# A change to a kernel

A Trainium2 kernel in Tile for eight cores. Each change is traced through the code before it is run; then its result is given, and at the end why.

## The inputs

From the reference program:

~~~python
D_MODEL = 1024
BATCH = 1
SEQ = 1024
DEPTH = 2
GRID_W = 64
CTX_LEN = 256
RET_HEADS = 4
RET_DK = 64
RET_DV = 64
RET_CHUNK = 128
MLA_HEADS = 8
MLA_Q_RANK = 256
MLA_KV_RANK = 128
MLA_NOPE = 64
MLA_ROPE = 32
MLA_DV = 64
MLA_QBLOCK = 128
WIN_Q_HEADS = 4
WIN_KV_HEADS = 2
WIN_DH = 64
WINDOW = 128
WIN_BLOCK = 128
N_EXPERTS = 16
EXPERT_FF = 768
CAPACITY_FACTOR = 2
ROPE_BASE = 10000.0
NORM_EPS = 1e-6
GN_EPS = 1e-5
NEG_INF = -1e30
IN_SPLITS = (RET_HEADS * RET_DK, RET_HEADS * RET_DK, RET_HEADS * RET_DV, RET_HEADS * RET_DV,
             MLA_Q_RANK, MLA_KV_RANK, MLA_ROPE,
             WIN_Q_HEADS * WIN_DH, WIN_KV_HEADS * WIN_DH, WIN_KV_HEADS * WIN_DH)
IN_COLS = sum(IN_SPLITS)
kernel_name = 'hybrid_ret_mla_swa_ec_diffusion'
_drawn_inputs = setup_float32
def setup_float32(seed: int = 0) -> dict:
    key = jax.random.key(0)
    ks = iter(jax.random.split(key, 32))
    def nrm(shape, scale):
        return jax.random.normal(next(ks), shape, jnp.float32) * scale
    L, D = DEPTH, D_MODEL
    sched = -5.0 - jnp.arange(RET_HEADS, dtype=jnp.float32)
    return {
        'x': nrm((BATCH, SEQ, D), 1.0),
        'c': nrm((BATCH, D), 1.0),
        'ctx': nrm((BATCH, CTX_LEN, D), 1.0),
        'c_ctx': nrm((D,), 1.0),
        'norm1_g': 1.0 + nrm((L, D), 0.05),
        'norm2_g': 1.0 + nrm((L, D), 0.05),
        'ada_w': nrm((L, D, 6 * D), 0.5 * D ** -0.5),
        'ada_b': nrm((L, 6 * D), 0.02),
        'w_in': nrm((L, D, IN_COLS), D ** -0.5),
        'ret_decay_f': sched + nrm((L, RET_HEADS), 0.1),
        'ret_decay_b': sched + nrm((L, RET_HEADS), 0.1),
        'mla_qnorm_g': 1.0 + nrm((L, MLA_Q_RANK), 0.05),
        'mla_kvnorm_g': 1.0 + nrm((L, MLA_KV_RANK), 0.05),
        'mla_w_uq': nrm((L, MLA_Q_RANK, MLA_HEADS, MLA_NOPE + MLA_ROPE), MLA_Q_RANK ** -0.5),
        'mla_w_uk': nrm((L, MLA_KV_RANK, MLA_HEADS, MLA_NOPE), MLA_KV_RANK ** -0.5),
        'mla_w_uv': nrm((L, MLA_KV_RANK, MLA_HEADS, MLA_DV), MLA_KV_RANK ** -0.5),
        'win_sink': nrm((L, WIN_Q_HEADS), 0.5),
        'w_out': nrm((L, D, D), D ** -0.5),
        'router_w': nrm((L, D, N_EXPERTS), D ** -0.5),
        'exp_w_gate': nrm((L, N_EXPERTS, D, EXPERT_FF), D ** -0.5),
        'exp_w_up': nrm((L, N_EXPERTS, D, EXPERT_FF), D ** -0.5),
        'exp_w_down': nrm((L, N_EXPERTS, EXPERT_FF, D), EXPERT_FF ** -0.5),
        'final_g': 1.0 + nrm((D,), 0.05),
    }
def setup_float32(seed=0):
    import zlib
    import numpy as np
    out = dict(_drawn_inputs(seed))
    spreads = {}
    factors = {'norm1_g': 3.59,
     'norm2_g': 3.289,
     'mla_qnorm_g': 8.0,
     'mla_kvnorm_g': 8.0,
     'win_sink': 8.0}
    for name, (base, spread) in spreads.items():
        noise = np.random.default_rng([zlib.crc32(name.encode()), seed]).standard_normal(out[name].shape)
        drawn = base * np.exp(spread * noise) if base else spread * noise
        out[name] = __import__('jax').numpy.asarray(drawn.astype(out[name].dtype))
    for name, factor in factors.items():
        out[name] = (out[name] * factor).astype(out[name].dtype)
    return out
def setup_inputs():
    return {k: jnp.asarray(v).astype(jnp.bfloat16) for k, v in setup_float32(0).items()}
~~~

## The kernel

This version passes the check below. Parts that the changes do not touch are left out, as marked.

~~~python
from contextlib import ExitStack
import ml_dtypes
import numpy as np
import concourse.bass as bass
from concourse import mybir
F32, F16, BF = mybir.dt.float32, mybir.dt.float16, mybir.dt.bfloat16
AF, AL, AX = mybir.ActivationFunctionType, mybir.AluOpType, mybir.AxisListType
GROUPS = [list(range(8))]
DBG = None
STOP = None
BIG = 1e30
RQ, RK, RV, RG, CQ, CKV, KR, WQ, WK, WV = 0, 256, 512, 768, 1024, 1280, 1408, 1440, 1696, 1824
# ... lines 13 to 21 left out
class _Cols:
    def __init__(self):
        self.parts, self.at, self.n = [], {}, 0
    def add(self, name, arr):
        arr = np.asarray(arr, np.float64).reshape(128, -1)
        self.at[name] = (self.n, arr.shape[1])
        self.parts.append(arr)
        self.n += arr.shape[1]
    def full(self):
        return np.concatenate(self.parts, axis=1)
def _rope_tables(r, dh):
# ... lines 33 to 37 left out
    cos = np.ones((dh, 160))
    sin = np.zeros((dh, 160))
    for s in range(2):
        ang = pos[s][None, :] * inv[:, None]
        for u in range(2):
            rows = slice(s * half + u * q, s * half + (u + 1) * q)
# ... lines 44 to 54 left out
def _tables():
# ... lines 56 to 58 left out
    for r in range(8):
# ... lines 60 to 105 left out
        b.add("ones", np.ones((128, 128)))
# ... lines 107 to 116 left out
        for R in range(8):
            for bb in range(2):
                for e in range(2):
                    selc[R * 4 + bb * 2 + e, bb, e, R * 16:R * 16 + 16] = 1
# ... lines 121 to 127 left out
class _Pinned:
    def __init__(self, tc, engine):
        self.tc, self.engine, self.last = tc, engine, None
    def __getattr__(self, name):
        def call(*a, **k):
            r = getattr(self.engine, name)(*a, **k)
            if self.last is not None:
                self.tc.add_manual_dep(r.ins, self.last.ins.name, mybir.DependencyInfo(
                    mybir.DependencyClass.NoSync, mybir.DependencyReason.DATA), reason="order")
            self.last = r
            return r
        return call
class _Kernel:
    def __init__(self, tc, ins, outs, es):
        self.tc, self.nc, self.ins, self.outs = tc, tc.nc, ins, outs
        self.cp = es.enter_context(tc.sbuf_pool(name="cp", bufs=1))
# ... lines 144 to 146 left out
        self.p1, self.turn = None, 0
# ... lines 148 to 150 left out
    def sb(self, shape, dt, name, pool=None):
        return (pool or self.cp).tile(list(shape), dt, name=name, tag=name)
    def pt(self, dt=F32):
        self.turn += 1
        p, n = (self.p1, "tx") if self.p1 is not None and self.turn % 3 == 0 else (self.p2, "t")
        t = p.tile([128, 512], F32, name=n, tag=n)
        return t[:] if dt is F32 else t[:].bitcast(dt)
    def phase(self, kind):
        self.pes.close()
        self.p1 = None
# ... lines 161 to 164 left out
        elif kind == "i":
            self.pa, self.pc, self.p1 = pool("a", 2), pool("c", 1), pool("tx", 1)
# ... lines 167 to 173 left out
    def mm(self, out, lhsT, rhs, start=True, stop=True):
        return self.pe.matmul(out, lhsT=lhsT, rhs=rhs, start=start, stop=stop)
    def warm(self, n, rhs=None):
        t = self.pt()
        rhs = self.btab[:, 0:512] if rhs is None else rhs
        for _ in range(n):
            self.tc.keep_in_program_order(self.mm(t, self.idb, rhs))
    def tr(self, out, in_, ident):
        n = in_.shape[0]
        self.pe.transpose(out, in_, ident[0:n, 0:n])
    @staticmethod
    def bc(ap, axis, n):
        u = ap.unsqueeze(axis)
        shape = list(u.shape)
        shape[axis] = n
        return u.to_broadcast(shape)
    def rstd(self, out, in_, mult, eps):
        n = out.shape[0]
        self.nc.scalar.activation(out=out, in_=in_, func=AF.Ln, scale=mult, bias=self.tf("eps6" if eps == 1e-6 else "eps5")[0:n, :])
        self.nc.scalar.activation(out=out, in_=out, func=AF.Exp, scale=-0.5)
# ... lines 194 to 199 left out
    def setup(self):
        nc, ins, sb = self.nc, self.ins, self.sb
        V, A, P, S = nc.vector, nc.scalar, nc.gpsimd, nc.sync
# ... lines 203 to 211 left out
        rr = lambda k, pat: ins[k][tuple(slice(None) for _ in ins[k].shape)].rearrange(pat, p=128)
# ... lines 213 to 228 left out
        P.dma_start(out=xr[:], in_=ins["x"][0, :, :])
# ... lines 230 to 235 left out
        P.dma_start(out=vA[:], in_=rr("ada_b", "l (k p) -> (l k) p"))
        P.dma_start(out=vB[0:16, :], in_=rr("norm1_g", "l (k p) -> (l k) p"))
        P.dma_start(out=vB[16:32, :], in_=rr("norm2_g", "l (k p) -> (l k) p"))
        P.dma_start(out=vB[32:40, :], in_=rr("final_g", "(k p) -> k p"))
        P.dma_start(out=vB[40:44, :], in_=rr("mla_qnorm_g", "l (k p) -> (l k) p"))
        P.dma_start(out=vB[44:46, :], in_=ins["mla_kvnorm_g"][:, :])
# ... lines 242 to 248 left out
        self.id16 = sb([128, 128], F16, "id16")
        self.ones = sb([128, 128], F32, "ones")
        P.memset(self.ones[:], 1.0)
        t = self.pt(BF)
        self.tr(t[:, 0:16], vC[:, :], self.idb)
        cc = sb([128, 16], F32, "cc")
        th = sb([128, 16], F32, "th")
        V.tensor_copy(out=cc[:], in_=t[:, 0:16])
        A.activation(out=th[:], in_=cc[:], func=AF.Exp, scale=-1.0)
        V.tensor_scalar(out=th[:], in0=th[:], scalar1=1.0, scalar2=3e38, op0=AL.add, op1=AL.min)
        V.reciprocal(out=th[:], in_=th[:])
        V.tensor_tensor(out=th[:], in0=th[:], in1=cc[:], op=AL.mult)
        self.s4 = sb([128, 8, 4], F16, "s4")
        thv = th[:].rearrange("p (s k) -> p k s", s=2)
        V.tensor_copy(out=self.s4[:, :, 0:2], in_=thv)
        V.tensor_tensor(out=self.s4[:, :, 2:4], in0=thv, in1=self.s4[:, :, 0:2], op=AL.subtract)
        V.tensor_copy(out=self.idf[:], in_=self.idb)
        V.tensor_copy(out=self.id16[:], in_=self.idb)
        self.xT = sb([128, 8, 160], F32, "xT")
        self.xA = sb([128, 8, 160], F32, "xA")
        self.Bf = sb([128, 8, 160], F32, "Bf")
        self.sq = sb([128, 2, 160], F32, "sq")
        self.hh = sb([128, 8, 160], F16, "hh")
# ... lines 272 to 277 stand in the diff
        t = self.bank(BF)
        for k in range(8):
            self.tr(t[:, 128 * k:128 * k + 128], xr[:, 128 * k:128 * k + 128], self.idb)
        t2 = self.bank(BF)
        for k in range(8):
            self.tr(t2[:, 32 * k:32 * k + 32], cr[:, 128 * k:128 * k + 128], self.idb)
        for src, dst, n, s in ((xr, xn, 128, 0), (cr, cn, 32, 1)):
            A.activation(out=dst[:], in_=src[:], func=AF.Square, accum_out=tr_[0:n, s:s + 1])
        row = sb([4, 768], F32, "arow", self.sp)[:]
        mt = sb([48, 4, 128], F32, "modt", self.sp)[:]
        self.ada_rows(0, row)
        t3 = self.pt(BF)
        self.tr(t3[:, 0:96], vA[:, :], self.idb)
        self.adab = sb([128, 96], F32, "adab")
        V.tensor_copy(out=self.adab[:, 0:1], in_=self.s4[:, 0, 2:3])
        V.tensor_copy(out=self.adab[:], in_=t3[:, 0:96])
        t3 = self.pt(BF)
        self.tr(t3[:, 0:46], vB[:, :], self.idb)
        self.cB = sb([128, 46], F32, "cB")
        V.tensor_copy(out=self.cB[:, 0:1], in_=self.s4[:, 0, 2:3])
        V.tensor_copy(out=self.cB[:], in_=t3[:, 0:46])
        self.ada_exchange(0, row, mt)
        for src, dst, n, s in ((xr, xn, 128, 0), (cr, cn, 32, 1)):
            self.rstd(tr_[0:n, s:s + 1], tr_[0:n, s:s + 1], 1.0 / 1024, 1e-6)
# ... lines 302 to 304 left out
        for h in range(2):
# ... lines 306 to 308 left out
            A.copy(out=self.xA[:, 4 * h:4 * h + 4, 0:128], in_=t.rearrange("p (k t) -> p k t", k=4))
# ... lines 310 to 312 left out
        A.copy(out=self.xA[:, :, 128:160], in_=t[:, 0:256].rearrange("p (k t) -> p k t", k=8))
        P.tensor_copy(out=self.w_in[0:48, 0:8, 0], in_=mt[:, 0, 0:8])
        P.tensor_copy(out=self.w_in[0:48, 0:8, WQ], in_=mt[:, 0, 0:8])
        self.ada_finish(0, mt)
        self.warm(14, self.adw[0][:, 7, 0:512])
# ... lines 318 to 325 left out
        stage = self.Bf[:].rearrange("p k n -> p (k n)").bitcast(BF)
# ... lines 327 to 332 left out
        self.rw = sb([128, 8, 16], BF, "rw")
# ... lines 334 to 343 left out
        P.tensor_copy(out=self.iota[:], in_=self.tb("iota"))
        lg = sb([128, 2, 2, 4], F32, "lg")
        A.activation(out=lg[:], in_=dec[:], func=AF.Exp, scale=float(np.log(2.0)))
        A.activation(out=lg[:], in_=lg[:], func=AF.Ln, scale=-1.0, bias=1.0)
        self.lgB = lg
        lgP = sb([128, 2, 2, 2], F32, "lgP")
        lv = lg[:].rearrange("p l d (c g) -> p l d c g", g=2)
# ... lines 351 to 354 left out
        P.tensor_copy(out=self.snk[:], in_=snk[:])
# ... lines 356 to 358 left out
        for n, shape, dt in (("wkt", [128, 2, 4], F32), ("wct", [128, 2, 4], F32), ("cft", [128, 4, 8], F32), ("cct", [128, 4], F32),
                             ("gqt", [128, 2, 2, 128], F16), ("Dt", [128, 4, 128], F32),
                             ("Dct", [128, 4, 2, 32], F32)):
            setattr(self, n, sb(shape, dt, n))
# ... lines 363 to 374 left out
        ins, S = self.ins, self.nc.sync
        S.dma_start(out=self.uq, in_=ins["mla_w_uq"][l].rearrange("(k p) h e -> p k (h e)", p=128))
        S.dma_start(out=self.uk, in_=ins["mla_w_uk"][l].rearrange("r h e -> r (h e)"))
    def load_small(self, l):
        ins, S = self.ins, self.nc.sync
        S.dma_start(out=self.uv[:], in_=ins["mla_w_uv"][l])
        S.dma_start(out=self.rw[:], in_=ins["router_w"][l].rearrange("(k p) e -> p k e", p=128))
    def prep_small(self):
        P, V = self.nc.gpsimd, self.nc.vector
# ... lines 384 to 387 left out
        t = self.pt(BF)
# ... lines 389 to 391 left out
    def ada_rows(self, l, row):
# ... lines 393 to 398 left out
        self.nc.scalar.copy(out=row[:, 512:768], in_=t[1][0:4, 0:256])
    def ada_exchange(self, l, row, mt):
        with self.tc.collective(replica_groups=GROUPS, shared_outs=[mt], sems=1) as cc:
            (recv,) = cc.sems
            inc = cc.remote_dma_broadcast_einops(mt, row, remote_sem=recv, repeat="R s (c f) -> S (R c) s f", sizes={"c": 6})
            cc.wait_inc(recv, inc, acquire=[mt])
    def ada_finish(self, l, mt):
        V = self.nc.vector
        t = self.pt()
# ... lines 408 to 420 left out
    def ss_chunk(self, c, n):
        self.nc.scalar.activation(out=self.sq[:, c % 2, :n], in_=self.xT[:, c, :n], func=AF.Square)
        self.tc.keep_in_program_order(self.mm(self.O[:, 0:n], self.ones[:], self.sq[:, c % 2, :n], start=c == 0, stop=c == 7))
    def norm_end(self, n):
        self.rstd(self.nrs[:, :n], self.O[:, 0:n], 1.0 / 1024, 1e-6)
    def update(self, c, ps, l, j, n):
        V, mod = self.nc.vector, self.mods[l]
        for s, (a, b) in enumerate(((0, 128), (128, n))):
            if a < b:
                V.scalar_tensor_tensor(out=self.xT[:, c, a:b], in0=ps[:, a:b], scalar=mod[:, s, j, c:c + 1],
                                       in1=self.xT[:, c, a:b], op0=AL.mult, op1=AL.add)
    def norm_start(self, c, nxt):
        V, A, P = self.nc.vector, self.nc.scalar, self.nc.gpsimd
        keep = self.tc.keep_in_program_order
        l2, which, n2 = nxt
        if l2 == 2:
            A.activation(out=self.sq[:, c % 2, 0:128], in_=self.xT[:, c, 0:128], func=AF.Square)
            keep(self.mm(self.O[:, 0:1], self.sq[:, c % 2, 0:128], self.ones[:, 0:1], start=c == 0, stop=c == 7))
            V.tensor_scalar(out=self.xA[:, c, 0:128], in0=self.xT[:, c, 0:128], scalar1=self.cB[:, 32 + c:33 + c], scalar2=None, op0=AL.mult)
            if c % 2 == 0:
                self.fin = self.pt()
            self.tr(self.fin[:, 128 * (c % 2):128 * (c % 2) + 128], self.xA[:, c, 0:128], self.idf)
            if c % 2:
                A.copy(out=self.fout[:, 128 * c - 128:128 * c + 128], in_=self.fin[:, 0:256])
            return
        self.ss_chunk(c, n2)
        m2 = self.mods[l2]
        g = m2[:, 0, 3 * which + 1, c:c + 1]
        if c % 2:
            P.tensor_scalar(out=self.xA[:, c, 0:128], in0=self.xT[:, c, 0:128], scalar1=g, scalar2=None, op0=AL.mult)
        else:
            A.activation(out=self.xA[:, c, 0:128], in_=self.xT[:, c, 0:128], func=AF.Copy, scale=g)
# ... lines 453 to 458 stand in the diff
            if a < b:
                P.tensor_copy(out=self.Bf[:, :, a:b], in_=self.bc(self.mods[l][:, s, 3 * which, :], 2, b - a))
    def norm_apply(self, l, which, n, first=False, low=True):
        V, A, P = self.nc.vector, self.nc.scalar, self.nc.gpsimd
        x, mod = self.xA, self.mods[l]
        if first:
            for c in range(8):
                for s, (a, e) in enumerate(((0, 128), (128, n))):
                    g, h = (mod[:, s, 3 * which + j, c:c + 1] for j in (1, 0))
                    if c % 2:
                        A.activation(out=x[:, c, a:e], in_=x[:, c, a:e], func=AF.Identity, scale=g, bias=h)
                    else:
                        V.tensor_scalar(out=x[:, c, a:e], in0=x[:, c, a:e], scalar1=g, scalar2=h, op0=AL.mult, op1=AL.add)
                if c % 4 == 3:
                    q = slice(c - 3, c + 1)
                    A.copy(out=self.hh[:, q, :n], in_=x[:, q, :n])
                    (P if c > 4 else V).tensor_tensor(out=self.hl[:, q, :n], in0=x[:, q, :n], in1=self.hh[:, q, :n], op=AL.subtract)
            return
        for E, a, e in ((V, 0, 3), (V, 3, 6), (P, 6, 8)):
            q = slice(a, e)
            E.tensor_tensor(out=x[:, q, :n], in0=x[:, q, :n], in1=self.bc(self.nrs[:, :n], 1, e - a), op=AL.mult)
            E.tensor_tensor(out=x[:, q, :n] if low else self.hh[:, q, :n], in0=x[:, q, :n], in1=self.Bf[:, q, :n], op=AL.add)
            if low:
                A.copy(out=self.hh[:, q, :n], in_=x[:, q, :n])
        if low:
            for E, a, e in ((V, 0, 3), (V, 3, 6), (P, 6, 8)):
                q = slice(a, e)
                E.tensor_tensor(out=self.hl[:, q, :n], in0=x[:, q, :n], in1=self.hh[:, q, :n], op=AL.subtract)
    def proj(self, specs, n=160):
        w = self.w_in
        for part, h in (("h", self.hh), ("l", self.hl)):
# ... lines 490 to 495 left out
    def proj1(self, out, a, m, lo, n=160):
        for k in range(8):
            self.mm(out, self.w_in[:, k, a:a + m], self.hh[:, k, :n], start=k == 0, stop=k == 7 and not lo)
        if lo:
            for k in range(8):
                self.mm(out, self.w_in[:, k, a:a + m], self.hl[:, k, :n], start=False, stop=k == 7)
    def attention(self, l, pool):
        nc, tc = self.nc, self.tc
        V, A, P = nc.vector, nc.scalar, nc.gpsimd
        sb = lambda shape, dt, name: self.sb(shape, dt, name, pool)
        need = l == 0
        exact = l == 0
        T = 160 if need else 128
# ... lines 509 to 511 left out
        if exact:
            KVH, KRS, KV, KVL, KVT, n1 = 0, 160, 320, 448, 608, 736
            KK, WKL, WV_, WVL, RKC_, ST, n2 = (0, 160), 320, (480, 608), None, (736, 800), 864, 1376
            CKV_, CWV, CRV, CRK, nC = (0, 128), (256, 640), (384, 768), 1024, 1024
            nw = 736
        else:
            KVH, KRS, KV, KVL, KVT, n1 = 0, 160, 320, None, None, 448
            KK, WKL, WV_, RKC_, ST, n2 = (0, 0), None, (160,), None, 288, 800
# ... lines 520 to 523 left out
        pay2 = sb([128, n2], F16, "pay2")
        payc = sb([32, CRK + 256], F16, "payc")
        G1 = sb([128, 8, n1], F16, "G1")
        G2 = sb([128, 8, n2], F16, "G2")
# ... lines 528 to 530 left out
        rqT = sb([128, parts, 2, 160], F16, "rqT")
        pp = sb([128, 3, 1280], F16, "pp")
        ppT = sb([128, 2, 1280], F16, "ppT")
        tmpa = sb([128, 2, 160], F32, "tmpa")
        tmpb = sb([128, 2, 160], F32, "tmpb")
        tmpc = sb([128, 2, 160], F32, "tmpc")
        rs = sb([128, 160], F32, "rs")
        rsq = sb([128, 160], F32, "rsq")
        P.memset(pay1[96:128, KRS:KRS + 160], 0.0)
        qrs = sb([96 if exact else 128, 8, 160], F16, "qrs")
        if not exact:
            P.memset(qrs[:], 0.0)
        arena = {"w": [self.w_in[:].rearrange("p k n -> p (k n)"), 0],
                 "x": [self.xA[:].rearrange("p k n -> p (k n)").bitcast(F16), 0],
                 "h": [self.hh[:].rearrange("p k n -> p (k n)"), 0],
                 "l": [self.hl[:].rearrange("p k n -> p (k n)"), 0]}
        def view(where, n, dt=F16):
            a = arena[where]
            a[1] += n
            return a[0][:, a[1] - n:a[1]].bitcast(dt)
        self.norm_apply(l, 0, 160, first=l == 0, low=exact)
        if l:
            self.load_uq(l)
# ... lines 554 to 559 stand in the diff
        pcq = [b5[2][:, 0:T], b5[3][:, 0:T]]
        self.proj([(pkv, CKV, 128, exact), (pkr, KR, 32, exact)])
        A.activation(out=tmpa[:, 0, :], in_=pkv, func=AF.Square)
        t = self.pt()
        self.mm(t[:, 0:160], self.ones[:], tmpa[:, 0, :])
        self.rstd(rs[:], t[:, 0:160], 1.0 / 128, 1e-6)
        V.tensor_tensor(out=rs[:], in0=pkv, in1=rs[:], op=AL.mult)
        V.tensor_copy(out=pay1[:, KVH:KVH + 160], in_=rs[:])
        if exact:
            V.tensor_tensor(out=pay1[:, KVL:KVL + 160], in0=rs[:], in1=pay1[:, KVH:KVH + 160], op=AL.subtract)
        krp = tmpc[0:32, 0, :]
        A.copy(out=krp, in_=pkr)
        t = self.pt()
        kp = self.perm["krrep"]
        self.mm(t[0:96, 0:160], kp[0:32, 0:96], krp)
        self.mm(t[0:96, 160:320], kp[0:32, 96:192], krp)
        V.tensor_tensor(out=tmpb[0:96, 0, :], in0=t[0:96, 0:160], in1=c32[0:96, :], op=AL.mult)
        V.tensor_tensor(out=tmpb[0:96, 1, :], in0=t[0:96, 160:320], in1=s32[0:96, :], op=AL.mult)
        V.tensor_tensor(out=tmpb[0:96, 0, :], in0=tmpb[0:96, 0, :], in1=tmpb[0:96, 1, :], op=AL.add)
        krs = pay1[0:96, KRS:KRS + 160]
        V.tensor_copy(out=krs, in_=tmpb[0:96, 0, :])
        if exact:
            V.tensor_tensor(out=krs[32:64], in0=tmpb[32:64, 0, :], in1=krs[32:64], op=AL.subtract)
        t = self.pt(F16)
        for i, src in enumerate((KVH, KVL)[:parts]):
            self.tr(t[:, 256 * i:256 * i + 128], pay1[:, src:src + 128], self.id16)
            A.copy(out=pay1[:, KVT_[i]:KVT_[i] + 128], in_=t[:, 256 * i:256 * i + 128])
            self.tr(t[0:32, 256 * i + 128:256 * i + 256], pay1[:, src + 128:src + 160], self.id16)
            A.copy(out=payc[:, CKV_[i]:CKV_[i] + 128], in_=t[0:32, 256 * i + 128:256 * i + 256])
        self.proj([(pcq[0], CQ, 128, exact), (pcq[1], CQ + 128, 128, exact)], T)
        self.proj([(pwk, WK, 128, exact)])
        with tc.collective(replica_groups=GROUPS, shared_outs=[G1[:], G2[:], Gc[:]], sems=3) as cc:
            r1, r2, r3 = cc.sems
            i1 = cc.remote_dma_broadcast_einops(G1[:], pay1[:], remote_sem=r1, repeat="R p c -> S p R c")
            for c in range(2):
                A.activation(out=tmpa[:, c, :T], in_=pcq[c], func=AF.Square)
            t = self.pt()
            for c in range(2):
                self.mm(t[:, 0:T], self.ones[:], tmpa[:, c, :T], start=c == 0, stop=c == 1)
            self.rstd(rsq[:, :T], t[:, 0:T], 1.0 / 256, 1e-6)
# ... lines 600 to 604 left out
            A.copy(out=cqh[:, :, :T], in_=tmpb[:, :, :T])
            if exact:
                V.tensor_tensor(out=cql[:, :, :T], in0=tmpb[:, :, :T], in1=cqh[:, :, :T], op=AL.subtract)
            A.copy(out=tmpc[:, 0, :], in_=pwk)
# ... lines 609 to 613 left out
            def split(dst, src):
                A.copy(out=dst[:, 0], in_=src)
# ... lines 616 to 622 left out
            if exact:
                V.tensor_tensor(out=tmpc[:, 0, :], in0=tmpc[:, 0, :], in1=tmpc[:, 1, :], op=AL.add)
                for c in range(2):
                    for g in range(2):
                        (A.copy if g == c else P.tensor_copy)(out=pay2[64 * g:64 * g + 64, KK[c]:KK[c] + 160], in_=tmpc[64 * c:64 * c + 64, 0, :])
                    q = slice(64 * c, 64 * c + 64)
# ... lines 629 to 642 left out
            t = self.pt(F16)
            for j, src in enumerate(srcs):
                self.tr(t[:, 128 * j:128 * j + 128], src[:, 0:128], self.id16)
            for i in range(parts):
                V.tensor_copy(out=rkv[:, i], in_=t[:, 384 * i + 128:384 * i + 384])
                A.copy(out=pay2[:, WV_[i]:WV_[i] + 128], in_=t[:, 384 * i:384 * i + 128])
            V.tensor_copy(out=rkv[:, parts], in_=t[:, 384 * parts:384 * parts + 256])
            t = self.pt(F16)
            for j, src in enumerate(srcs):
                self.tr(t[0:32, 128 * j:128 * j + 128], src[:, 128:160], self.id16)
            A.copy(out=payc[:, CWV[0]:CWV[0] + 128 * ns], in_=t[0:32, 0:128 * ns])
# ... lines 654 to 661 left out
            for s, (kk, vv) in enumerate(((kw, rkv[:, 0]), (kwc, payc[:, CRV[0]:CRV[0] + 256]))):
                t = self.pt()
# ... lines 664 to 668 left out
                for g in range(2):
                    (V.tensor_copy if g else A.copy)(out=st[64 * g:64 * g + 64, s], in_=tv[64 * g:64 * g + 64, :, 64 * g:64 * g + 64])
            i2 = cc.remote_dma_broadcast_einops(G2[:], pay2[:], remote_sem=r2, repeat="R p c -> S p R c")
            i3 = cc.remote_dma_broadcast_einops(Gc[:], payc[:, 0:nC], remote_sem=r3, repeat="R (b p) f -> S (R p) b f", sizes={"b": 2})
# ... lines 673 to 687 left out
            A.copy(out=tmpa[:, :, :T], in_=two(t))
# ... lines 689 to 694 left out
            A.copy(out=qrh[:, :, :T], in_=tmpa[:, :, :T])
# ... lines 696 to 698 left out
            for h4 in range(4):
                for s, src in enumerate((qrh, qrh, qrl) if exact else (qrh,)):
                    eng = (V.tensor_copy, A.copy, P.tensor_copy)[(h4 + s) % 3]
# ... lines 702 to 704 left out
            for j in range(2):
# ... lines 706 to 708 left out
                A.copy(out=qnh[:, 2 * j:2 * j + 2, :T], in_=two(t))
# ... lines 710 to 714 left out
            for i0, n in ((0, 3), (3, 1)):
                ts = [self.bank(), self.bank()]
                for i in range(n):
                    for s, qn in enumerate((qnh, qnl)[:parts]):
                        for g, q in enumerate((slice(0, 64), slice(64, 128))):
# ... lines 720 to 732 left out
        if l == 0:
            row = self.Bf[:].rearrange("p k n -> p (k n)")[0:4, 0:768]
# ... lines 735 to 756 left out
        everyp = slice(0, 128)
        hq = [slice(0, 64), slice(64, 128)]
# ... lines 759 to 765 left out
        self.pe, V, A = _Pinned(tc, nc.tensor), _Pinned(tc, nc.vector), _Pinned(tc, nc.scalar)
        def transposes(x, n):
            held = []
            def first(i):
                for a in range(0, n, 5):
                    t = self.pt(F16)
# ... lines 772 to 776 left out
                A.copy(out=ppT[:, i % 2, 128 * a:128 * (a + m)], in_=t[:, 0:128 * m])
# ... lines 778 to 780 left out
            x["T1"], x["T2"] = first, second
        def mla(h):
# ... lines 783 to 793 left out
            def R(i):
# ... lines 795 to 806 left out
            def PV(i):
                o = self.pt()[:, 0:128]
# ... lines 809 to 816 left out
            x.update(S=S, R=R, E=E, N=N, PV=PV)
# ... lines 818 to 822 left out
        def put_y(k, n, t, a, b):
            A.copy(out=yT[:, 0, k:k + n, a:b], in_=t)
            if exact:
                V.tensor_tensor(out=yT[:, 1, k:k + n, a:b], in0=t, in1=yT[:, 0, k:k + n, a:b], op=AL.subtract)
        def up(j):
# ... lines 828 to 830 left out
            t = self.pt()
# ... lines 832 to 836 left out
        def win(c):
            x = {}
            q = slice(2 * c, 2 * c + 2)
# ... lines 840 to 853 left out
            def R(i):
# ... lines 855 to 875 left out
            def PV(i):
                o = self.pt()[:, 0:128]
# ... lines 878 to 885 left out
            x.update(S=S, R=R, E=E, N=N, PV=PV)
            transposes(x, 10)
            return x
        def ctxq():
            x = {}
            def S(i):
                x["S_"] = S = self.pa.tile([128, 1024], F32, name="A", tag="A")[:, 0:768]
                for g in range(2):
                    q = slice(128 * g, 128 * g + 128)
# ... lines 895 to 900 left out
            def R(i):
# ... lines 902 to 918 left out
            def PV(i):
                pT = ppT[:, i % 2]
                t = self.pt()
# ... lines 922 to 942 left out
            x.update(S=S, R=R, E=E, N=N, PV=PV, U=U)
# ... lines 944 to 952 left out
        def ret():
# ... lines 954 to 968 left out
            def R(i):
                S = x["S_"]
# ... lines 971 to 981 left out
            def E(i):
                if exact:
                    A.copy(out=scT[:, 0], in_=tmpd)
                    A.copy(out=scc[:, 0], in_=f2)
# ... lines 986 to 989 left out
            def T1(i):
                x["t"] = t = self.pt()
                for R in range(8):
                    self.mm(t[:, 0:256], self.id16[:], G2[:, R, ST + 256:ST + 512], start=R == 0, stop=R == 7)
            def T2(i):
                V.tensor_tensor(out=stc[:], in0=x["t"][:, 0:256].rearrange("p (x e) -> p x e", x=4), in1=self.bc(self.cct[:], 2, 64), op=AL.mult)
            def PV(i):
                t = self.pt()
                for R in range(8):
                    self.mm(t[:, 0:256], self.id16[:], stx[:, R].rearrange("p x e -> p (x e)"), start=R == 0, stop=R == 7)
                for g, q in enumerate(hq):
                    V.tensor_tensor(out=stt[q, g], in0=t[q, 0:256].rearrange("p (x e) -> p x e", x=4), in1=stc[q], op=AL.add)
            def U(i):
                y = self.pt()
# ... lines 1004 to 1016 left out
                for k, n, a0, z in sets:
                    A.copy(out=ysb[0:n, z:z + 256], in_=y[0:n, z:z + 256])
            gst, gmv, grs = sb([128, 8, 6], F32, "gst"), sb([128, 8, 2], F32, "gmv"), sb([128, 8], F32, "grs")
            def W1(i):
# ... lines 1021 to 1023 left out
                for k, n, a0, z in sets:
                    for h in range(z // 64, z // 64 + 4):
                        V.bn_aggr(out=gmv[0:n, h, :], in_=gst[0:n, h, :])
                    g = slice(z // 64, z // 64 + 4)
# ... lines 1028 to 1034 left out
            def W3(i):
                t = self.pt()
# ... lines 1037 to 1046 left out
            x.update(S=S, R=R, E=E, N=N, T1=T1, T2=T2, PV=PV, U=U, W1=W1, W2=W2, W3=W3)
# ... lines 1048 to 1052 left out
        P.tensor_scalar(out=nsnk[:, 0:4], in0=self.snk[:, l, :], scalar1=-1.0, scalar2=None, op0=AL.mult)
        P.tensor_scalar(out=nsnk[:, 4:5], in0=self.snkP[:, l:l + 1], scalar1=-1.0, scalar2=None, op0=AL.mult)
# ... lines 1055 to 1064 left out
        def window_queries():
            V, A = nc.vector, nc.scalar
            t = self.pt()
            for c in range(2):
                self.proj1(t[:, 160 * c:160 * c + T], WQ + 128 * c, 128, exact, T)
            A.copy(out=tmpc[:, :, :T], in_=two(t))
        def window_rope():
            V, A = nc.vector, nc.scalar
            t = self.pt()
# ... lines 1074 to 1078 left out
            if exact:
                A.copy(out=qhi[:, :, :T], in_=tmpc[:, :, :T])
                wv4 = wq2[:].rearrange("p (c g) t -> p c g t", g=2)
                for g in range(2):
                    q = slice(64 * g, 64 * g + 64)
                    V.tensor_tensor(out=wv4[64:128, :, g, :T], in0=tmpc[q, :, :T], in1=qhi[q, :, :T], op=AL.subtract)
                    (A.copy if g else P.tensor_copy)(out=wv4[0:64, :, g, :T], in_=tmpc[q, :, :T])
            for c in range(2):
                for g in range(2):
                    (A.copy, P.tensor_copy)[(c + g) % 2](out=wqk[64 * c:64 * c + 64, g, :T], in_=tmpc[64 * g:64 * g + 64, c, :T])
# ... lines 1089 to 1091 left out
        def retention_queries():
            V, A = nc.vector, nc.scalar
            t = self.pt()
# ... lines 1095 to 1101 left out
        def retention_gate():
            V, A = nc.vector, nc.scalar
            t = self.pt()
# ... lines 1105 to 1116 left out
        order = (("S", 0), ("E", 1), ("T1", 2), ("R", 0), ("T2", 2), ("N", 1), ("PV", 3), ("U", 4), ("W1", 5), ("W2", 6), ("W3", 7))
# ... lines 1118 to 1124 left out
                for n, k in enumerate(ks):
                    for s in range(parts):
                        self.mm(o, self.w_out[:, k, 512 * q + 128 * c:512 * q + 128 * c + 128], yT[:, s, k, :T],
                                start=new and c % 2 + n + s == 0, stop=last and c % 2 == 1 and n == len(ks) - 1 and s == parts - 1)
        late = (5, 7)
        for step in range(n_ + 4):
            for name, lag in order:
                if 0 <= step - lag < n_ and name in items[step - lag]:
                    items[step - lag][name](step - lag)
                if name == "S" and step == 1:
                    window_queries()
                if name == "R" and step == 1:
                    retention_queries()
                    retention_gate()
                    window_rope()
                    P.memset(stt, 0.0)
                    for i, d in enumerate((7, 0, 1)):
                        nc.sync.dma_start(out=Gw[:, i:i + 1, :], in_=G2[:, bass.ds((self.pid + d) % 8, 1), 0:nw])
            if step == n_:
                project(0, (0, 1, 6, 2, 3), False)
            if step == n_ + 1:
                project(0, (4,), False)
# ... lines 1147 to 1152 stand in the diff
            for c in range(4):
# ... lines 1154 to 1161 stand in the diff
            self.ada_finish(1, mt)
        for s in range(parts):
            self.dbg("yT%d%d" % (l, s), yT[:, s, :, :T])
        self.phase("b")
        self.dbg("xa%d" % l, self.xT[:])
    def decay_tables(self, l):
        A, lb = self.nc.scalar, self.lgB
        for d, (a, b) in enumerate((("wkf", "twf"), ("wkb", "twb"))):
            A.activation(out=self.wkt[:, d, :], in_=lb[:, l, d, :], func=AF.Exp, scale=self.tf(a))
            A.activation(out=self.wct[:, d, :], in_=lb[:, l, d, :], func=AF.Exp, scale=self.tf(b))
    def decay_late(self, l, Db):
        V, A, P = self.nc.vector, self.nc.scalar, self.nc.gpsimd
        lb, lp = self.lgB, self.lgP
        act = lambda **k: self.tc.keep_in_program_order(A.activation(**k)) if l else A.activation(**k)
        for d, (a, b, q) in enumerate((("cdf", "ccf", "qf"), ("cdb", "ccb", "qb"))):
            for c in range(2):
                s = lp[:, l, d, c:c + 1]
                act(out=self.cft[:, 2 * d + c, :], in_=self.tf(a), func=AF.Exp, scale=s)
                act(out=self.cct[:, 2 * d + c:2 * d + c + 1], in_=self.tf(b), func=AF.Exp, scale=s)
                act(out=self.gqt[:, d, c, :], in_=self.tf(q), func=AF.Exp, scale=s)
        for h in range(4):
            act(out=self.Dt[:, h, :], in_=self.tf("df"), func=AF.Exp, scale=lb[:, l, 0, h:h + 1])
# ... lines 1184 to 1186 left out
            tv = Db.rearrange("p h (b t) -> p h b t", b=4)[:, :, 0:2, :]
            for h in range(4):
                act(out=self.Dct[:, h], in_=self.tf("dcf").rearrange("p (b t) -> p b t", b=2), func=AF.Exp, scale=lb[:, l, 0, h:h + 1])
                act(out=tv[:, h], in_=self.tf("dcb").rearrange("p (b t) -> p b t", b=2), func=AF.Exp, scale=lb[:, l, 1, h:h + 1])
            V.tensor_tensor(out=self.Dct[:], in0=self.Dct[:], in1=tv, op=AL.add)
    def moe(self, l, pool):
        nc, tc, ins = self.nc, self.tc, self.ins
        V, A, P, SP = nc.vector, nc.scalar, nc.gpsimd, nc.sync
        sb = lambda shape, dt, name: self.sb(shape, dt, name, pool)
        need = l == 0
        T = 160 if need else 128
        win = self.w_in[:].rearrange("p k n -> p (k n)")
        used = [8 * 1952]
        def scratch(n, dt):
            used[0] -= n
            return win[:, used[0]:used[0] + n].bitcast(dt)
        wd0 = sb([128, 6, 1024], BF, "wd0")
        wgu1 = sb([128, 2, 8, 768], BF, "wgu1")
        wd1 = sb([128, 6, 1024], BF, "wd1")
        wgu, wd = (self.wgu0, wgu1), (wd0, wd1)
        def load_down(e):
            for h in range(3):
# ... lines 1209 to 1225 stand in the diff
        V.tensor_reduce(out=mx[:, 0:ng, 0], in_=lg, axis=AX.X, op=AL.max)
        V.tensor_scalar(out=mx[:, 0:ng, 1], in0=mx[:, 0:ng, 0], scalar1=-1.0, scalar2=None, op0=AL.mult)
        for g in range(ng):
            A.activation(out=af[:, g], in_=lg[:, g], func=AF.Exp, bias=mx[:, g, 1:2], scale=1.0, accum_out=mx[:, g, 2:3])
        V.reciprocal(out=mx[:, 0:ng, 3], in_=mx[:, 0:ng, 2])
        V.tensor_tensor(out=af[:], in0=af[:], in1=self.bc(mx[:, 0:ng, 3], 2, 16), op=AL.mult)
        self.dbg("aff%d0" % l, af[:])
        r1 = sb([128, ng, 16], F32, "raf1")
        V.tensor_copy(out=pc[:, :, :, 0], in_=af[:])
        V.tensor_tensor(out=pc[:, :, :, 1], in0=af[:], in1=pc[:, :, :, 0], op=AL.subtract)
        V.tensor_tensor(out=r1[:], in0=af[:], in1=pc[:, :, :, 0], op=AL.subtract)
        V.tensor_tensor(out=pc[:, :, :, 2], in0=r1[:], in1=pc[:, :, :, 1], op=AL.subtract)
        t2 = self.pt(BF)
        for g in range(ng):
            self.tr(t2[0:48, 128 * g:128 * g + 128], pc[:, g].rearrange("p e j -> p (e j)"), self.idb)
        V.tensor_copy(out=A48[:, 0:128], in_=t2[0:48, 0:128])
        if need:
            V.tensor_copy(out=A48[:, 128:160], in_=t2[0:48, 224:256])
        P.tensor_copy(out=wgu1[0:48, :, :, 0], in_=A48[:, 0:16].rearrange("p (j k) -> p j k", j=2))
        P.tensor_copy(out=wd1[0:48, :, 0], in_=A48[:, 0:6])
        for j, nme in enumerate(("exp_w_gate", "exp_w_up")):
            for h in range(4):
# ... lines 1248 to 1253 stand in the diff
            self.tr(t[:, 128 * k:128 * k + 128], self.hh[:, k, 0:128], self.id16)
        A.copy(out=ht[:, 0:512], in_=t[:, 0:512])
        V.tensor_copy(out=ht[:, 512:1024], in_=t[:, 512:1024])
        hall = self.w_out[:].bitcast(F16)
        A6 = sb([6, 8, 160], BF, "A6")
        souts = [A6[:, :, :T], hall]
        if need:
            hc = sb([32, 1024], F16, "hc")
            t = self.bank(F16)
            for k in range(8):
                self.tr(t[0:32, 128 * k:128 * k + 128], self.hh[:, k, 128:160], self.id16)
            V.tensor_copy(out=hc[:], in_=t[0:32, :])
            hcall = sb([128, 2, 1024], F16, "hcall")
            souts.append(hcall[:])
        with tc.collective(replica_groups=GROUPS, shared_outs=souts, sems=len(souts)) as cc:
            i0 = cc.remote_dma_broadcast_einops(A6[:, :, :T], A48[:, :T], remote_sem=cc.sems[0], rearrange="R (S q) t -> S q R t")
            i1 = cc.remote_dma_broadcast_einops(hall, ht[:], remote_sem=cc.sems[1], repeat="R p c -> S p R c")
            if need:
                i2 = cc.remote_dma_broadcast_einops(hcall[:], hc[:], remote_sem=cc.sems[2], repeat="R (b p) f -> S (R p) b f", sizes={"b": 2})
            cc.wait_inc(cc.sems[0], i0, acquire=[A6[:, :, :T]])
            own = sb([128, 10, 2], F32, "own")
            t = self.pt()
            i6 = self.idb[0:6, 0:6]
            nb = 10 if need else 8
            if need:
                A6c = sb([6, 2, 8, 16], BF, "A6c")
                V.tensor_copy(out=A6c[:], in_=A6[:, :, 128:160].rearrange("q r (b t) -> q b r t", b=2))
            for j in range(nb):
                lh = A6[:, j, 0:128] if j < 8 else A6c[:, j - 8].rearrange("q r t -> q (r t)")
                self.mm(t[:, 6 * j:6 * j + 6], lh, i6)
            self.phase("r")
            sel = [self.tb("sel6")[0:6, 128 * e:128 * e + 128] for e in range(2)]
            A6b = A6[:, :, 128:160].rearrange("p r (b t) -> p b r t", b=2) if need else None
            for x in range(2):
                for i in range(2):
                    self.mm(self.X[x][:, 512 * i:512 * i + 512], sel[0], A6[:, 4 * i:4 * i + 4, 0:128])
# ... lines 1290 to 1296 stand in the diff
            nown = sb([128, 10, 2], F32, "nown")
            V.tensor_scalar(out=nown[:, 0:nb], in0=own[:, 0:nb], scalar1=-1.0, scalar2=None, op0=AL.mult)
            rank = sb([128, 2, 10], F32, "rank")
            mask = sb([128, 2, 10], F32, "mask")
            mb = sb([128, 2, 10], BF, "mb")
            pos = sb([128, 2, 10], F32, "pos")
            posb = sb([128, 10, 2], BF, "posb")
            gt = sb([128, 10, 2, 2], F16, "gt")
            junk = scratch(2 * 1024, F16).rearrange("p (e n) -> p e n", e=2)
            xb = scratch(2 * 1280, F32)
            OH = scratch(8 * 2 * 128, F16).rearrange("p (e j s) -> p e j s", j=8, e=2)
            OHc = scratch(2 * 2 * 32, F16).rearrange("p (e j s) -> p e j s", j=2, e=2)
            ohT = sb([128, 2, 8, 128], F16, "ohT")
            ohc = sb([128, 2, 2, 32], F16, "ohc")
            def slots(e, xs2, own, nown):
                for j in range(nb):
                    x, xc = xs2[j % 2]
                    v, n = (x, 1024) if j < 8 else (xc, 256)
                    if j % 2 == 0:
                        V.tensor_scalar(out=junk[:, 0, 0:n], in0=v, scalar1=own[:, j:j + 1], scalar2=0.0,
                                        op0=AL.is_gt, op1=AL.add, accum_out=rank[:, e, j:j + 1])
                    else:
                        A.activation(out=junk[:, 1, 0:n], in_=v, func=AF.Sign, bias=nown[:, j:j + 1], scale=1.0,
# ... lines 1320 to 1322 left out
                t = self.pt()
                self.mm(t[:, 0:nb], self.tb("tri"), mb[:, e, 0:nb], start=True, stop=False)
                for j in range(7):
                    self.mm(t[:, j + 1:8], self.tb("ones"), mb[:, e, j:j + 1].to_broadcast([128, 7 - j]), start=False, stop=j == 6 and not need)
                if need:
                    self.mm(t[:, 9:10], self.tb("ones"), mb[:, e, 8:9], start=False, stop=True)
# ... lines 1329 to 1335 left out
                A.copy(out=posb[:, 0:nb, e], in_=pos[:, e, 0:nb])
# ... lines 1337 to 1339 left out
            for i in range(2):
                self.mm(ts[i], sel[1], A6[:, 4 * i:4 * i + 4, 0:128])
                A.copy(out=xb[:, 512 * i:512 * i + 512], in_=ts[i])
            if need:
                self.mm(ts[2][:, 0:256], sel[1], A6b)
                A.copy(out=xb[:, 1024:1280], in_=ts[2][:, 0:256])
# ... lines 1346 to 1361 left out
        def gather(e):
            for c0 in range(0, 8, 2):
# ... lines 1364 to 1371 left out
                (V.tensor_copy if c0 % 4 else A.copy)(out=xs[:, c0:c0 + 2, e, 0:T], in_=t[:, 0:320].rearrange("p (i s) -> p i s", i=2)[:, :, 0:T])
        def gates(e):
            t = self.pt()
# ... lines 1375 to 1404 left out
        def down(e, sent):
            def ctx():
# ... lines 1407 to 1410 left out
                for q in range(4):
                    s = slice(32 * q, 32 * q + 32)
# ... lines 1413 to 1417 left out
            for a in range(4):
                t = self.pt() if e else self.bank()
# ... lines 1420 to 1444 left out
        t = self.pt(BF)
# ... lines 1446 to 1459 left out
        def sender(cc, s):
            def sent(e, a):
                if a < 4:
                    incs[e, a] = cc.remote_dma_broadcast_einops(halves(e)[a], ysx[e][:, 256 * a:256 * a + 256], remote_sem=s[a], repeat="R p c -> S p R c")
                else:
                    incs[e, 4] = cc.remote_dma_broadcast_einops(ycall[e], ysc[e][:], remote_sem=s[4], repeat="R (h s) f -> S (R s) h f", sizes={"h": 2})
# ... lines 1466 to 1469 left out
        with tc.collective(replica_groups=GROUPS, shared_outs=souts, sems=len(souts)) as cc:
            sems = list(cc.sems)
            p0 = cc.remote_dma_broadcast_einops(prows[:], prow[:], remote_sem=sems[0], rearrange="R (S q) t -> S q R t")
            if need:
                p1 = cc.remote_dma_broadcast_einops(prcs[:], prc[:], remote_sem=sems[1], rearrange="R q (S p) -> S (R q) p")
# ... lines 1475 to 1477 left out
            if need:
                cc.wait_inc(sems[1], p1, acquire=[prcs[:]])
            gather(1)
            for ee in range(2):
                for i in range(2):
                    t = self.pt()
# ... lines 1484 to 1486 left out
            if need:
                t = self.pt()
# ... lines 1489 to 1508 left out
        with tc.collective(replica_groups=GROUPS, shared_outs=souts, sems=len(souts)) as cc:
# ... lines 1510 to 1517 left out
            def send_out(a):
                fin.append(cc.remote_dma_broadcast_einops(fall[:, :, 256 * a:256 * a + 256], self.fout[:, 256 * a:256 * a + 256],
                                                          remote_sem=sems[4 + a], repeat="R p c -> S p R c"))
# ... lines 1521 to 1533 left out
            if l == 0:
                self.norm_end(160)
                self.warm(9)
            if l == 1:
                self.rstd(self.nrs[:, 0:1], self.O[:, 0:1], 1.0 / 1024, 1e-6)
                V.tensor_copy(out=self.nrs[:, 16:32], in_=self.nrs[:, 0:1].to_broadcast([128, 16]))
                fin.append(cc.remote_dma_broadcast_einops(nall[:], self.nrs[:, 16:32], remote_sem=sems[8], repeat="R p c -> S p R c"))
# ... lines 1541 to 1571 left out
~~~

## The check

Each version is built for the chip and then run in the instruction-level simulator with its race detector on. The run must end, and the outputs must be finite and agree with the reference within bounds. A version can fail by a data race, a semaphore race, a deadlock, NaN or inf, wrong values, a read of memory that it has not written, or a refusal by the build. The simulator fills memory that was never written with NaN and refuses most reads of bytes that still belong to an earlier tile. Tile gives a tile its slot at its first write; tiles of one tag take their slots in the order in which the code first writes them, while other ready work may be reordered; a deadlock over slots is found when the kernel is built.

## Change 1, to the kernel above

~~~diff
--- before.py
+++ after.py
@@ -272,6 +272,8 @@
         self.hl = sb([128, 8, 160], F16, "hl")
         self.nrs = sb([128, 160], F32, "nrs")
         self.mods = []
+        for n, shape in (("rwf", [128, 8, 16]), ("cst", [128, 2, 16]), ("lg", [128, 2, 16]), ("ncol", [128, 2])):
+            setattr(self, n, sb(shape, F32, n))
         xn = sb([128, 1024], F32, "xn", self.sp)
         cn = sb([32, 1024], F32, "cn", self.sp)
         tr_ = sb([128, 2], F32, "tokrs", self.sp)
@@ -453,6 +455,23 @@
         if n2 > 128:
             P.tensor_scalar(out=self.xA[:, c, 128:n2], in0=self.xT[:, c, 128:n2], scalar1=m2[:, 1, 3 * which + 1, c:c + 1],
                             scalar2=None, op0=AL.mult)
+        if which:
+            for s in range(2 if n2 > 128 else 1):
+                q = slice(32 * s, 32 * s + 128)
+                keep(self.mm(self.R[:, 64 + s:65 + s], self.sq[:, c % 2, q], self.ones[:, 0:1], start=c + s == 0, stop=False))
+                keep(self.mm(self.R[:, 16 * s:16 * s + 16], self.xA[:, c, q], self.rwf[:, c, :], start=False,
+                             stop=c == 7 and s == (n2 > 128)))
+    def router_shift(self, ng):
+        t = self.pt()
+        for s in range(ng):
+            for c in range(8):
+                self.mm(t[:, 16 * s:16 * s + 16], self.Bf[:, c, 32 * s:32 * s + 128], self.rwf[:, c, :], start=c == 0, stop=c == 7)
+        self.nc.scalar.copy(out=self.cst[:, 0:ng], in_=t[:, 0:16 * ng].rearrange("p (g e) -> p g e", g=ng))
+    def router_end(self, ng):
+        self.rstd(self.ncol[:, 0:ng], self.R[:, 64:64 + ng], 1.0 / 1024, 1e-6)
+        for s in range(ng):
+            self.nc.vector.scalar_tensor_tensor(out=self.lg[:, s], in0=self.R[:, 16 * s:16 * s + 16], scalar=self.ncol[:, s:s + 1],
+                                                in1=self.cst[:, s], op0=AL.mult, op1=AL.add)
     def shift_tile(self, l, which, n):
         P = self.nc.gpsimd
         for s, (a, b) in enumerate(((0, 128), (128, n))):
@@ -554,6 +573,7 @@
             self.load_gu0(l)
             self.load_w_out(l)
         self.prep_small()
+        P.tensor_copy(out=self.rwf[:], in_=self.rw[:])
         self.dbg("h%d" % l, self.hh[:])
         b5 = [self.bank() for i in range(5)]
         pkv, pkr, pwk = b5[0][:, 0:160], b5[1][0:32, 0:160], b5[4][:, 0:160]
@@ -1147,6 +1167,8 @@
                 project(1, (0, 1, 6, 2, 3, 4), False)
         V, A = nc.vector, nc.scalar
         self.O = self.pc.tile([128, 512], F32, name="C", tag="C")
+        self.R = self.p1.tile([128, 512], F32, name="tx", tag="tx")[:]
+        self.p1 = None
         self.shift_tile(l, 1, T)
         for q in range(2):
             project(q, late, True)
@@ -1154,8 +1176,10 @@
                 self.update(4 * q + c, acc[q][:, 512 * (c // 2) + 160 * (c % 2):][:, 0:160], l, 2, T)
             if q == 0:
                 self.pe = nc.tensor
+        self.router_shift(2 if need else 1)
         for c in range(8):
             self.norm_start(c, (l, 1, T))
+        self.router_end(2 if need else 1)
         self.norm_end(T)
         self.warm(8)
         if l == 0:
@@ -1209,17 +1233,9 @@
                 SP.dma_start(out=wd[e][:, 2 * h:2 * h + 2, :],
                              in_=ins["exp_w_down"][l, e, 256 * h:256 * h + 256, :].rearrange("(k p) n -> p k n", p=128))
         load_down(0)
-        self.norm_apply(l, 1, T)
-        t = self.pt()
         ng = 2 if need else 1
-        for g in range(ng):
-            i = 0
-            for hx in (self.hh, self.hl):
-                for k in range(8):
-                    self.mm(t[:, 16 * g:16 * g + 16], hx[:, k, 32 * g:32 * g + 128], self.rw[:, k, :], start=i == 0, stop=i == 15)
-                    i += 1
         A48 = sb([48, 160], BF, "A48")
-        lg = t[:, 0:16 * ng].rearrange("p (g e) -> p g e", g=ng)
+        lg = self.lg[:, 0:ng]
         mx = sb([128, 2, 4], F32, "rmx")
         af = sb([128, ng, 16], F32, "raf")
         pc = sb([128, ng, 16, 3], BF, "rpc")
@@ -1248,6 +1264,7 @@
                 SP.dma_start(out=wgu1[:, j, 2 * h:2 * h + 2, :],
                              in_=ins[nme][l, 1, 256 * h:256 * h + 256, :].rearrange("(k p) n -> p k n", p=128))
         load_down(1)
+        self.norm_apply(l, 1, T, low=False)
         ht = sb([128, 1024], F16, "ht")
         t = self.bank(F16)
         for k in range(8):
@@ -1290,7 +1307,7 @@
             if need:
                 for x in range(2):
                     self.mm(self.XC[x][:, 0:256], sel[0], A6b)
-            self.warm(12)
+            self.warm(10 if need else 9)
             own3 = sb([128, 10, 2, 3], F32, "own3")
             V.tensor_copy(out=own3[:, 0:nb], in_=t[:, 0:6 * nb].rearrange("p (j e q) -> p j e q", e=2, q=3))
             V.tensor_reduce(out=own[:, 0:nb], in_=own3[:, 0:nb], axis=AX.X, op=AL.add)
~~~

### Trace

1. Hunks in order.
- Setup: four F32 tiles `rwf`, `cst`, `lg`, `ncol`, made by `sb(shape, F32, n)` with no pool, so in `cp` (bufs=1), tag equal to name.
- `norm_start`: for `which`, two extra matmuls per group into bank `self.R`, columns 64+s and 16s..16s+15.
- New `router_shift` (a `pt` bank, `Bf`, `rwf`, `cst`) and `router_end` (`R`, `ncol`, `cst`, `lg`).
- `attention`: P copies `rw` to `rwf`.
- `attention` end: `self.R` takes the one "tx" slot, then `p1 = None`; the two router calls are added.
- `moe`: old router matmuls leave; `lg` becomes `self.lg[:, 0:ng]`; `norm_apply(..., low=False)` moves after `load_down(1)`; `warm(12)` becomes 10 or 9.

2. Accumulation in `R`. Do several groups open in one bank destroy each other? At c=0, s=0 the column-64 matmul has `start=c + s == 0` true and M=128 (q = 0:128). Per the Trainium skill on PSUM, this clears the written bits of the 2 KiB bank over all four quadrants. The logits matmul at columns 0..15 has start False and finds clear bits, so it overwrites. At s=1 (q = 32:160), column 65 has c+s=1, start False, and overwrites; columns 16..31 likewise. At c=3 no start occurs, so all add. At c=7, s=1 the last logits matmul carries stop. With n2=128 only s=0 runs and `s == (n2 > 128)` is 0 == False, true. Columns are disjoint, and `keep` holds the order with the starter first. The sums come out right.

3. Operands of those matmuls. `sq[:, c % 2, q]` is written by `ss_chunk` just before, over :n2, so 32:160 is covered when n2=160. `xA[:, c, 0:128]` comes from P or A, and 128:160 from P. All are F32 in SBUF, the output is F32 in PSUM, one bank. `sq` has two halves; the extra read at c only delays the write at c+2, an ordinary dependency. `self.ones` is memset in setup.

4. Slots in PSUM. `self.R = self.p1.tile(... tag="tx")` is the last "tx" tile of the phase, because `p1 = None` follows and `pt` then takes only "t". Earlier "tx" tiles are read by work that precedes it. `router_shift` and `warm` use "t" and do not need `R` released. `router_end` reads `R` before `phase("b")` closes the pools. The `phase` call before this point is left out, but `pa` and `pc` tags "A" and "C" in use match the printed kind "i", which makes `p1`. No wait here returns on itself.

5. `router_shift`. `Bf` is filled by `shift_tile(l, 1, T)` before it: 0:128 and 128:160 for T=160, only 0:128 for T=128, where only s=0 is read. Group s=1 starts at c=0 and clears the bits of group 0, which is already complete; its data stay. ACT copies 16·ng columns to `cst`. `rwf` has been written by P in the same attention, after `rw` was loaded for this layer.

6. Arithmetic. The old logits are (x·g·rstd + shift)·rw; the new ones are rstd·Σ(x·g·rw) + Σ(shift·rw). `ncol` is the per-partition token rstd, since column 64+s has tokens on partitions. In group 1, partitions 96..127 are ctx tokens, as in the old slice 32:160. `scalar_tensor_tensor` has one PSUM tensor input, `R`; `cst` and `ncol` are in SBUF at partition 0. The operands are legal and the formula agrees.

7. `norm_apply` moved with low=False. Each engine multiplies `xA` by `nrs`, then adds `Bf` into `hh` directly; `hh` is then transposed for `ht`. The old path rounded the same F32 sum into `hh`. The removed router was the printed reader of `hl` in `moe`. `mx`, `af` and the rest now read SBUF `lg`, with the same shape [128, ng, 16].

8. The new tiles' names. Does any tag already exist in `cp`? Later in the printed passing code stands `lg = sb([128, 2, 2, 4], F32, "lg")`, then `self.lgB = lg`. No pool is given there, and `sb` sets `tag=name` and takes `pool or self.cp`. So the decay tile and the router tile share tag "lg" in a pool with bufs=1: one slot, sized to 128 bytes per partition, for two tiles. The attribute `self.lg` is not overwritten, since the old one is a local and then `lgB`; the collision is of the slot alone.

9. Who owns the slot? It is given at first write. `lgB` is written in setup (`A.activation(out=lg[:], in_=dec[:], ...)`), so it takes the slot first. `self.lg` is first written in `router_end` of layer 0. That write must wait until `lgB` is released, and a release depends on all accessors. `lgB` is read by `decay_tables(l)` and `decay_late(l)` with `lb[:, l, ...]`, so for l=1 as well.

10. Can the l=1 reads run before the l=0 router write? Their calls are left out. `decay_late(1)` writes `Dt`, `gqt`, `cft`, `cct`, which layer 0's attention reads first; that alone would permit them before `router_end(0)`. However, `act` wraps them as `keep_in_program_order(...) if l`, so they may not be hoisted freely over earlier work. If they stand in the code after layer 0's router, they follow ACT work such as `A.activation(out=af[:, g], in_=lg[:, g], ...)`, which needs `self.lg`. Then the chain closes: `self.lg` waits for the release of `lgB`, the release waits for the l=1 decay activations, these wait in kept order behind work that needs `self.lg`. Only a call placed before `router_end(0)`, or a kept order that ignores that work, would leave it open. The layer-1 tables overwrite those which layer 0's attention uses, so a place after that attention is the natural one.

11. Remaining places. `warm(10 if need else 9)` only changes filler matmuls. The growth in `cp` is small (`rwf` 512 bytes, `cst` 128, `ncol` 8, 64 more in the slot of `lg`, plus padding), and the total cannot be formed.

12. Weighing. PSUM grouping, operands, formula and the moved `norm_apply` close. The tag "lg" does not: two long-lived tiles need one slot at overlapping times, and the second one's first write waits for reads belonging to layer 1. A slot deadlock is found when the kernel is built, before any value is computed. The unseen position of the l=1 decay calls is the only remaining doubt; the forecast is a deadlock.

Verdict before the run: it deadlocks (chance of passing: 14 in 100).

### Result

The version deadlocked.

~~~text
concourse.bass_interp.DeadlockException: Deadlock detected!
Tile lg_173 (needed by I-2083, InstTensorScalarPtr from kernel.py::473) is waiting for a slot of tag 'lg' (without tag= or offset=, a tile's tag is its name) of pool 'cp' (bufs=1); all of that tag's slots are held by lg_322.
If the tiles on a line above must be live at the same time, raise bufs= for their tag or give some of them another tag.
Core 0, ins I-2084, InstTensorScalarPtr from kernel.py::473 deadlocked waiting for instruction I-2083, InstTensorScalarPtr from kernel.py::473 to start in instruction I-2084
Core 0, ins I-2106, BassTilePoolBoundary (release boundary of pool pstx) from kernel.py::159 deadlocked waiting for instruction I-2083, InstTensorScalarPtr from kernel.py::473 to complete in instruction I-2106
Core 0, ins I-2106, BassTilePoolBoundary (release boundary of pool pstx) from kernel.py::159 deadlocked waiting for instruction I-2084, InstTensorScalarPtr from kernel.py::473 to complete in instruction I-2106
Core 0, ins I-2112, BassTilePoolBoundary (alloc boundary of pool pso) from kernel.py::161 deadlocked waiting for instruction I-2106, BassTilePoolBoundary (release boundary of pool pstx) from kernel.py::159 to complete in instruction I-2112
Core 0, ins I-2130, InstTensorReduce from kernel.py::1242 deadlocked waiting for instruction I-2084, InstTensorScalarPtr from kernel.py::473 to complete in instruction I-2130
Core 0, ins I-2130, InstTensorReduce from kernel.py::1242 deadlocked waiting for instruction I-2083, InstTensorScalarPtr from kernel.py::473 to complete in instruction I-2130
Core 0, ins I-2131, InstTensorScalarPtr from kernel.py::1243 deadlocked waiting for instruction I-2130, InstTensorReduce from kernel.py::1242 to complete in instruction I-2131
Core 0, ins I-2132, InstActivation from kernel.py::1245 deadlocked waiting for instruction I-2083, InstTensorScalarPtr from kernel.py::473 to complete in instruction I-2132
[cut]
~~~

## Why change 1 failed

Another version passed the same check. Against the failing version (the hunks that bear on the fault; 4 others are left out):

~~~diff
--- before.py
+++ after.py
@@ -272,8 +272,6 @@
         self.hl = sb([128, 8, 160], F16, "hl")
         self.nrs = sb([128, 160], F32, "nrs")
         self.mods = []
-        for n, shape in (("rwf", [128, 8, 16]), ("cst", [128, 2, 16]), ("lg", [128, 2, 16]), ("ncol", [128, 2])):
-            setattr(self, n, sb(shape, F32, n))
         xn = sb([128, 1024], F32, "xn", self.sp)
         cn = sb([32, 1024], F32, "cn", self.sp)
         tr_ = sb([128, 2], F32, "tokrs", self.sp)
@@ -448,30 +446,13 @@
         self.ss_chunk(c, n2)
         m2 = self.mods[l2]
         g = m2[:, 0, 3 * which + 1, c:c + 1]
-        if c % 2:
+        if c % 4 == 3:
             P.tensor_scalar(out=self.xA[:, c, 0:128], in0=self.xT[:, c, 0:128], scalar1=g, scalar2=None, op0=AL.mult)
         else:
             A.activation(out=self.xA[:, c, 0:128], in_=self.xT[:, c, 0:128], func=AF.Copy, scale=g)
         if n2 > 128:
             P.tensor_scalar(out=self.xA[:, c, 128:n2], in0=self.xT[:, c, 128:n2], scalar1=m2[:, 1, 3 * which + 1, c:c + 1],
                             scalar2=None, op0=AL.mult)
-        if which:
-            for s in range(2 if n2 > 128 else 1):
-                q = slice(32 * s, 32 * s + 128)
-                keep(self.mm(self.R[:, 64 + s:65 + s], self.sq[:, c % 2, q], self.ones[:, 0:1], start=c + s == 0, stop=False))
-                keep(self.mm(self.R[:, 16 * s:16 * s + 16], self.xA[:, c, q], self.rwf[:, c, :], start=False,
-                             stop=c == 7 and s == (n2 > 128)))
-    def router_shift(self, ng):
-        t = self.pt()
-        for s in range(ng):
-            for c in range(8):
-                self.mm(t[:, 16 * s:16 * s + 16], self.Bf[:, c, 32 * s:32 * s + 128], self.rwf[:, c, :], start=c == 0, stop=c == 7)
-        self.nc.scalar.copy(out=self.cst[:, 0:ng], in_=t[:, 0:16 * ng].rearrange("p (g e) -> p g e", g=ng))
-    def router_end(self, ng):
-        self.rstd(self.ncol[:, 0:ng], self.R[:, 64:64 + ng], 1.0 / 1024, 1e-6)
-        for s in range(ng):
-            self.nc.vector.scalar_tensor_tensor(out=self.lg[:, s], in0=self.R[:, 16 * s:16 * s + 16], scalar=self.ncol[:, s:s + 1],
-                                                in1=self.cst[:, s], op0=AL.mult, op1=AL.add)
     def shift_tile(self, l, which, n):
         P = self.nc.gpsimd
         for s, (a, b) in enumerate(((0, 128), (128, n))):
@@ -1176,10 +1154,8 @@
                 self.update(4 * q + c, acc[q][:, 512 * (c // 2) + 160 * (c % 2):][:, 0:160], l, 2, T)
             if q == 0:
                 self.pe = nc.tensor
-        self.router_shift(2 if need else 1)
         for c in range(8):
             self.norm_start(c, (l, 1, T))
-        self.router_end(2 if need else 1)
         self.norm_end(T)
         self.warm(8)
         if l == 0:
@@ -1233,9 +1209,19 @@
                 SP.dma_start(out=wd[e][:, 2 * h:2 * h + 2, :],
                              in_=ins["exp_w_down"][l, e, 256 * h:256 * h + 256, :].rearrange("(k p) n -> p k n", p=128))
         load_down(0)
+        self.norm_apply(l, 1, T)
+        t = self.pt()
         ng = 2 if need else 1
+        first = self.pe = _Pinned(tc, nc.tensor)
+        for g in range(ng):
+            i = 0
+            for hx in (self.hh, self.hl):
+                for k in range(8):
+                    self.mm(t[:, 16 * g:16 * g + 16], hx[:, k, 32 * g:32 * g + 128], self.rw[:, k, :], start=i == 0, stop=i == 15)
+                    i += 1
+        self.pe = nc.tensor
         A48 = sb([48, 160], BF, "A48")
-        lg = self.lg[:, 0:ng]
+        lg = t[:, 0:16 * ng].rearrange("p (g e) -> p g e", g=ng)
         mx = sb([128, 2, 4], F32, "rmx")
         af = sb([128, ng, 16], F32, "raf")
         pc = sb([128, ng, 16, 3], BF, "rpc")
~~~

`setattr(self, n, sb(shape, F32, n))` makes a router tile named `lg`. Setup's `lg = sb([128, 2, 2, 4], F32, "lg")`, kept as `self.lgB`, has the same name. `sb` uses `tag=name` and falls back to pool `cp`, `bufs=1`, so both tiles share one slot. The deciding rule comes from the message and the stated slot rule: a slot goes to the first-written tile.

Setup's `A.activation(out=lg[:], in_=dec[:], ...)` writes the decay tile first, so it holds the slot: `lg_322`. The router tile, `lg_173`, is first written by `router_end`'s `scalar_tensor_tensor`, I-2083. I-2084 (s=1) waits on I-2083. The `pstx` release boundary I-2106 and the reduce I-2130 wait on both.

The readers still holding `lg_322` are likely the layer-1 `lb[:, l, ...]` activations, ordered behind this stuck work; the printed part of the message does not name them.

The repair deletes the setup tiles and `router_end`, and takes the logits again as `lg = t[:, 0:16 * ng]...` from a PSUM tile. That cures the clash, since in the printed code only the decay tile then uses tag `lg`. In the printed kernel before the change it had the tag alone too.

On a chip. The build stops while the instructions are being ordered, so no program exists and nothing reaches a chip.

The trace in hindsight. Steps 8 and 9 decided it: the shared tag in `cp`, and `lgB` taking the slot first.



Step 10 rested on left-out calls; its kept order covers `decay_late` only, since `decay_tables` uses plain `A.activation`. The message settles its doubt: `lg_322` was still held when I-2083 needed the slot, though which reader held it is not printed. Step 4 assumed earlier "tx" readers in left-out lines. Step 5's "already complete" names no line that orders the two `router_shift` groups (not run). The trace named no second fault.

To carry over. When a change adds a tile through a helper that uses the name as tag, look for that name already in the same pool: with `bufs=1`, two tiles alive together under one tag can stop the build.
